# A change to a kernel

A Trainium2 kernel in raw Bass. Each change is traced through the code before it is run; then its result is given, and at the end why.

## The inputs

From the reference program:

~~~python
D_MODEL = 1024
BATCH = 1
SEQ = 512
DEPTH = 1
ROPE_THETA = 500000.0
EPS = 1e-6
Q_BLOCK = 128
NEG = -1e30
MLA_HEADS = 8
MLA_NOPE = 64
MLA_ROPE = 32
MLA_QK = MLA_NOPE + MLA_ROPE
MLA_V = 64
MLA_Q_LORA = 768
MLA_KV_LORA = 256
NSA_HEADS = 8
NSA_KV_GROUPS = 2
NSA_REP = NSA_HEADS // NSA_KV_GROUPS
NSA_HEAD = 64
NSA_ROT = NSA_HEAD // 4
CMP_LEN = 32
CMP_STRIDE = 16
CMP_HIDDEN = 256
SEL_LEN = 64
SEL_TOP = 8
SEL_Q_BLOCK = 64
WINDOW = 256
N_NSA_BRANCH = 3
FORCE_BONUS = 1e4
KV_W = NSA_KV_GROUPS * NSA_HEAD
N_BRANCH = 2
D_FF = -(-8 * D_MODEL // (3 * 256)) * 256
N_MOD = 6
IN_SIZES = (MLA_Q_LORA, MLA_KV_LORA, MLA_ROPE, NSA_HEADS * NSA_HEAD,
            KV_W, KV_W, KV_W, KV_W, KV_W, KV_W,
            NSA_HEADS * N_NSA_BRANCH, D_MODEL, D_MODEL)
D_IN = sum(IN_SIZES)
DEPTH_2 = 2
HEAD_DIM = 64
N_HEADS = D_MODEL // HEAD_DIM
N_HEADS_A = N_HEADS // 4
N_HEADS_B = N_HEADS // 4
N_HEADS_C = N_HEADS - N_HEADS_A - N_HEADS_B
WIDTH_A = N_HEADS_A * HEAD_DIM
def setup_inputs(seed=0):
    out = dict(first_inputs(seed))
    for name, value in second_inputs(seed + 1).items():
        if name != "x":
            out[name + "_2"] = value
    return out
def setup_inputs(seed=0):
    import zlib
    import numpy as np
    out = dict(_drawn_inputs(seed))
    spreads = {}
    factors = {'norm1_gain': 8.0,
     'mla_q_a_gain': 8.0,
     'mla_kv_a_gain': 8.0,
     'mla_q_gain': 8.0,
     'mla_k_gain': 8.0,
     'nsa_q_gain': 8.0,
     'nsa_kc_gain': 8.0,
     'nsa_ks_gain': 8.0,
     'nsa_kw_gain': 8.0,
     'cmp_pos_k': 8.0,
     'cmp_w1_k': 3.048,
     'cmp_w2_k': 3.172,
     'cmp_pos_v': 4.097,
     'norm2_gain': 7.092,
     'g_mix_2': 2.992,
     'lambda_k1_2': 4.108,
     'lambda_q2_2': 2.84,
     'g_diff_2': 42.848,
     'g_ffn_2': 7.945,
     'conv_b_2': 15.498,
     'g_final_2': 22.924}
    for name, (base, spread) in spreads.items():
        noise = np.random.default_rng([zlib.crc32(name.encode()), seed]).standard_normal(out[name].shape)
        drawn = base * np.exp(spread * noise) if base else spread * noise
        out[name] = __import__('jax').numpy.asarray(drawn.astype(out[name].dtype))
    for name, factor in factors.items():
        out[name] = (out[name] * factor).astype(out[name].dtype)
    return out
~~~

## The kernel

This version passes the check below. Parts that the changes do not touch are left out, as marked.

~~~python
import math
from contextlib import ExitStack
import numpy as np
import concourse.bass as bass
from concourse import mybir
D_MODEL, SEQ = 1024, 512
P = 128
KD = D_MODEL // P
TT = SEQ // P
LAYERS = 2
MLA_HEADS, MLA_NOPE, MLA_ROPE, MLA_V = 8, 64, 32, 64
MLA_QK = MLA_NOPE + MLA_ROPE
Q_LORA, KV_LORA = 768, 256
HEADS, GROUPS, HD = 8, 2, 64
# ... lines 15 to 61 left out
def build(nc, xT_d, slabs_d, ada_d, c_d, cols_d, rows_d, consts_d, strips_d, pos_d, cpos_d,
# ... lines 63 to 67 left out
    with ctx:
        def sb(name, shape, dt=f32):
            return ctx.enter_context(nc.sbuf_tensor(name, shape, dt))
        def sem(name):
            return ctx.enter_context(nc.semaphore(name))
# ... lines 73 to 78 left out
        rows = sb("rows", [P, NROW])
        consts = sb("consts", [P, NCONST])
        strip2 = sb("strip2", [P, SEQ])
        mod = sb("mod", [P, N_ADA])
        trig = sb("trig", [P, 2, TT, N_FREQ])
        ctrig = sb("ctrig", [P, 2, ROT // 2])
        posi = sb("posi", [P, 2 * TT + 1], i32)
        stats = sb("stats", [P, 256])
        small = sb("small", [P, 64])
        zero_c = sb("zero_c", [P, 2])
        negmax = sb("negmax", [P, 8])
        rowsum = sb("rowsum", [P, 4, TT])
        arena_at = -(-nc.sbuf_base // 32) * 32
        arena_size = 122880
        sb("arena", [P, arena_size // 4])
        def at(name, offset, shape, dt=f32):
            n = 4 * int(np.prod(shape[1:]))
            assert offset + n <= arena_size, (name, offset + n)
            return nc.alloc_sbuf_tensor_at(name, shape, dt, offset=arena_at + offset)
# ... lines 98 to 166 left out
        z2 = at("z2", 32768, [P, 6, TT, 512])
        t4 = at("t4", 81920, [P, KD + 1, SEQ])
        T2 = at("T2", 0, [P, 16, SEQ])
        T2a = at("T2a", 57344, [P, 8, SEQ])
# ... lines 171 to 176 stand in the diff
        diag = at("diag", 116736, [P, P])
        tok = stats[:, 248:252]
        ratio = stats[:, 252:256]
# ... lines 180 to 182 left out
        PS = ctx.enter_context(nc.psum_tensor("PS", [P, 8, 512], f32))
# ... lines 184 to 192 left out
        ident, mean_w = const("ident"), const("mean")
        causal = const("causal")
        halves, quarters = small[:, 32:34], small[:, 34:38]
# ... lines 196 to 212 left out
        banks_drained, bank_done, bank_free = sem("banks_drained"), sem("bank_done"), sem("bank_free")
# ... lines 214 to 236 left out
        q_taken_act, q_taken_dve = sem("q_taken_act"), sem("q_taken_dve")
        kv_done, kv_taken = sem("kv_done"), sem("kv_taken")
        mla_sq, mla_sum, mla_root, mla_inv = sem("mla_sq"), sem("mla_sum"), sem("mla_root"), sem("mla_inv")
# ... lines 240 to 245 stand in the diff
        probsT_ready, copied_act, copied_dve = sem("probsT_ready"), sem("copied_act"), sem("copied_dve")
        pv_done, out_used = sem("pv_done"), sem("out_used")
        stored = sem("stored")
        block = ctx.enter_context(nc.Block())
        @block.sync
        def _(sp):
# ... lines 252 to 254 left out
            def load_slab(slot, n):
                src = slabs_d[n] if isinstance(n, int) else slabs_d[ds(n, 1)].rearrange("o p f -> (o p) f")
                sp.dma_start(raw[:, slot, :], src).then_inc(slab_loaded[slot], 16)
            def load_ada(slot, n, home):
                sp.dma_start(home[:, slot, :], ada_d[n]).then_inc(ada_loaded[slot], 16)
# ... lines 260 to 267 left out
            for dst, src in ((cols[:], cols_d), (consts[:], consts_d)):
                sp.dma_start(dst, src).then_inc(const_loaded, 16)
# ... lines 270 to 272 left out
            for dst, src in ((rows[:], rows_d.partition_broadcast(P)), (strip2[:], strips_d[0]),
# ... lines 274 to 278 left out
                sp.dma_start(dst, src).then_inc(rest_loaded, 16)
# ... lines 280 to 283 left out
            def some_ada(m0, home, first=None):
                for k in range(KD):
                    if m0 + k >= 2:
                        sp.wait_ge(ada_used, m0 + k - 1)
# ... lines 288 to 312 left out
        def _(pool):
# ... lines 314 to 393 left out
        class Place:
            def __init__(self):
                self.meets = self.slab = self.drain = self.norms = self.bank = 0
# ... lines 397 to 399 left out
        def meeting(name, eng, at_):
            def meet(n=1):
                for _ in range(n):
                    at_.meets += 1
                    eng.drain().then_inc(arrived[name], 1)
                    for other in ("pe", "act", "dve"):
                        eng.wait_ge(arrived[other], at_.meets)
            return meet
        def slab_view(t, slot, k, n):
# ... lines 409 to 415 stand in the diff
                self.scores, self.values, self.sums = [], [], []
                for m, jb in enumerate(jobs):
                    self.sums.append([sum(len(x["q"]) for x in jobs[:m]) + c for c in range(len(jb["q"]))])
                    for j in (3, 0, 2, 1):
# ... lines 420 to 447 stand in the diff
            return j == TT - 1 and len(jb["q"]) == 1
        def key_range(job, j):
            lo = max(0, j - 2) if job["window"] else 0
            return lo, j - lo + 1
        def job(q, k, v, out, strip=None, window=False, coef=None, mode="set", turned_by=None):
            return dict(q=q if isinstance(q, tuple) else (q,), k=k, v=v, out=out, strip=strip, window=window, coef=coef, mode=mode, turned_by=turned_by)
# ... lines 454 to 466 left out
        mla_jobs = [job(mla_q[h], mla_k[h], lambda kb, h=h: kv_x[:, kb, h, MLA_QK:],
                        O_mla[:, :, 64 * h:64 * h + 64], causal, turned_by=h + 1) for h in range(MLA_HEADS)]
        mla_turns = []
        for h in range(MLA_HEADS):
            mla_turns.append((lambda tt, h=h: q_m[:, tt, MLA_QK * h:MLA_QK * h + MLA_QK], mla_q[h]))
            mla_turns.append((lambda tt, h=h: kv_x[:, tt, h, 0:MLA_QK], mla_k[h]))
        MLA_STEP0, MLA_STEPS = 30, 3
        ADA_STEPS = [10 + 3 * k for k in range(KD)] + [35 + 4 * k for k in range(KD)]
# ... lines 475 to 493 stand in the diff
        def apart(n, src, slots, slot0, masks):
            parts = [(slots[:, slot0 + i, :], masks[:, i:i + 1]) for i in range(masks.shape[1])]
            return (src, P, parts, []) if n % 2 == 0 else (src, P, [], parts)
        def turned_counts(items):
            out, a, d = [], 0, 0
            for _, _, acts, dves in items:
                a, d = a + len(acts), d + len(dves)
                out.append((a, d))
            return out
# ... lines 503 to 506 left out
        def nsa_parts(n):
            if n < REP:
                return [(qT_u[:, n, :], -HD ** -0.5)] + [(qT_n[:, 2 * n + g, :], halves[:, g:g + 1])
                                                        for g in range(GROUPS)]
# ... lines 511 to 523 stand in the diff
        c_splits = turn_split(lambda tt, i: z[:, 2, tt, 128 * i:128 * i + 128] if i < 4
                              else z[:, 3, tt, 128 * (i - 4):128 * (i - 4) + 128], c_hi, c_lo, 8,
                              [col("q_a", i) for i in range(6)] + [col("kv_a", i) for i in range(2)])
        om_splits = turn_split(lambda tt, i: O_mla[:, tt, 128 * i:128 * i + 128], OmT_hi, OmT_lo, 4)
        on_splits = turn_split(lambda tt, i: O_nsa[:, tt, 128 * i:128 * i + 128], OnT_hi, OnT_lo, 4)
        o2_splits = turn_split(lambda tt, i: O2[:, tt, 128 * i:128 * i + 128], o_hi, o_lo, 8)
        @block.tensor
        def _(pe):
            at_ = Place()
            meet = meeting("pe", pe, at_)
# ... lines 534 to 558 left out
            def part_waits(n=KD):
                base = at_.part
                at_.part += n
                return lambda k: pe.wait_ge(part_low, base + k + 1)
            def slab_tokens(slot, hi, lo, k0, nk, n, banks, halves, start, stop, ready=None,
                            banks_ready=None, between=None):
# ... lines 565 to 597 left out
            def input_tokens(hi, lo, n_chunks, t):
                low0 = KD * (at_.mixes)
                def ready(k):
# ... lines 601 to 609 left out
                def two(i, first):
# ... lines 611 to 656 left out
            def project_ffn(t, mean):
# ... lines 658 to 662 left out
                def one(slot, n, k0, start, stop):
# ... lines 664 to 672 left out
                base, par = at_.slab, at_.slab % 2
# ... lines 674 to 688 left out
            def gates():
                ready, par = part_waits(), at_.slab % 2
                for q in range(4):
                    if q >= 2:
                        pe.wait_ge(turned_dve, at_.turn_d - (2 if q == 2 else 0))
                    feature_slab_fill((par + q) % 2, q, at_.slab + q, g_hi, g_lo, ready if q == 0 else None)
                for q in range(4):
                    pe.wait_ge(banks_drained, at_.drain + q + 1)
# ... lines 697 to 699 left out
            def ffn_up():
                base, par, drained = at_.slab, at_.slab % 2, at_.ffn
                ready = part_waits()
                def pair(i, half, guarded):
# ... lines 704 to 716 left out
            def turn(items, split=False, bank0=0, ready=None):
                counts = None if split else turned_counts(items)
                for n, it in enumerate(items):
                    src, w = it[0], (P if split else it[1])
                    if ready:
                        ready(n)
                    if n >= 8 and split:
                        pe.wait_ge(turned_dve if n % 2 else turned_act,
                                   (at_.turn_d if n % 2 else at_.turn_a) + (n - 8) // 2 + 1)
                    elif n >= 8:
                        _, _, acts, dves = items[n - 8]
                        if acts:
                            pe.wait_ge(turned_act, at_.turn_a + counts[n - 8][0])
                        if dves:
                            pe.wait_ge(turned_dve, at_.turn_d + counts[n - 8][1])
                    for tt in range(TT):
                        last = nc.tensor.transpose(PS[0:w, (bank0 + n) % 8, 128 * tt:128 * tt + 128], src(tt), ident)
                    last.then_inc(turned, 1)
                at_.turn += len(items)
                at_.turn_a += len(items) if split else counts[-1][0]
                at_.turn_d += len(items) if split else counts[-1][1]
# ... lines 738 to 744 stand in the diff
                for m, j, _ in plan.values:
                    if on_vector(jobs[m], j):
                        d += 1
                        copies.append((copied_dve, d))
                    else:
                        a += 1
                        copies.append((copied_act, a))
# ... lines 752 to 754 left out
                for step in range(plan.steps):
                    if step < n:
                        m, c, j, _ = plan.scores[step]
                        lo, nb = key_range(jobs[m], j)
                        if banks_ready:
                            banks_ready(step)
                        if jobs[m]["turned_by"] and step % TT == 0:
                            pe.wait_ge(mla_act, jobs[m]["turned_by"])
                            pe.wait_ge(mla_dve, jobs[m]["turned_by"])
                        if step >= s_banks:
                            pe.wait_ge(scores_masked, g0 + step - s_banks + 1)
# ... lines 766 to 773 stand in the diff
                        if len(jobs[m]["q"]) == 2:
                            pe.wait_ge(combined, joined[v])
                        else:
                            pe.wait_ge(probs_ready, g0 + i + 1)
                        if v >= PT_BANKS:
                            pe.wait_ge(*copies[v - PT_BANKS])
                        for b in range(nb):
# ... lines 781 to 784 left out
                    for v in plan.pvs.get(step, ()):
                        m, j, _ = plan.values[v]
                        lo, nb = key_range(jobs[m], j)
                        pe.wait_ge(*copies[v])
                        if v % TT == 0 and m >= O_BANKS:
                            pe.wait_ge(out_used, m0 + m - O_BANKS + 1)
# ... lines 791 to 811 left out
            def compress_hidden(kv):
                pe.wait_ge(flat_ready, kv + 1)
                pe.wait_ge(cmpw_loaded[kv], 16)
                pe.wait_ge(banks_drained, 2)
# ... lines 816 to 929 left out
            base = at_.turn_d - KD
            for s in range(N_QB):
                pe.wait_ge(slab_split, at_.slab + 1)
                slab_tokens(at_.slab % 2, c_hi, c_lo, 2 * s, 2, Q_LORA, 4, 2, s == 0, s == N_QB - 1,
                            ready=lambda k: pe.wait_ge(turned_dve, base + k + 1),
                            banks_ready=(lambda tt: pe.wait_ge(turned_dve, base + 2 * tt + 2)) if s == 0 else None)
# ... lines 936 to 976 left out
            def on_bank_ready(n):
                pe.wait_ge(banks_drained, at_.drain - (3 if n < 2 else 2))
            turn(on_splits, split=True, ready=on_bank_ready)
            on_turned = at_.turn_d
            def om_bank_ready(b):
                if b < 4:
                    pe.wait_ge(turned_dve, on_turned - 3 + b)
                else:
                    pe.wait_ge(banks_drained, at_.drain - (1 if b < 6 else 0))
# ... lines 986 to 995 left out
                project_ffn(t, mean)
            mlp(t4)
# ... lines 998 to 1024 stand in the diff
                order = [i for _, i, _ in O2_TURNS] + [3]
                def o2_banks(b):
                    if b < 3:
                        pe.wait_ge(scores_masked, at_.tile)
                    elif b == 3:
                        pe.wait_ge(turned_dve, base + KD)
# ... lines 1031 to 1033 left out
                    else:
                        pe.wait_ge(out_used, m0 + len(two_jobs))
# ... lines 1036 to 1039 left out
                slab_features(at_.slab % 2, 2, 1024, lambda k: o_hi[:, k, :], lambda k: o_lo[:, k, :],
                              lambda b: b, True, False, ready=lambda k: pe.wait_ge(turned_dve, base + order.index(k) + 1),
                              bank_ready=o2_banks, order=(0, 1, 2, 4, 5, 6, 7, 3), after=last_turn)
                at_.slab += 1
                project(o_hi, o_lo, N_WOUT, lambda k: pe.wait_ge(turned_dve, base + order.index(k) + 1),
# ... lines 1045 to 1049 left out
        def _(act):
            at_ = Place()
            meet = meeting("act", act, at_)
# ... lines 1053 to 1076 left out
            def gained(t, hi, gain):
                A(small[:, 8:9], eps_c, ACT.Sqrt)
                for k in range(KD):
                    act.wait_ge(x_ready, at_.x + k + 1)
                    A(PS[:, k, :] if k in (0, 2, 4) else t[:, k, :], xT[:, k, :], ACT.Square).then_inc(sq_ready, 1)
                    A(hi[:, k, :], xT[:, k, :], ACT.Copy, scale=gain[:, k:k + 1]).then_inc(gain_hi, 1)
# ... lines 1083 to 1087 left out
            def evacuate(dst, n_chunks):
                act.wait_ge(tok_inv, at_.mixes)
                with act.Fori(0, n_chunks // 2) as i:
                    for par in (0, 1):
# ... lines 1092 to 1094 left out
                        last.then_inc(banks_drained, 1)
                at_.slab += 2 * n_chunks
            def turn(items):
                for n, (_, w, acts, _) in enumerate(items):
                    if acts:
                        act.wait_ge(turned, at_.turn + n + 1)
                    for dst, scale in acts:
                        A(dst, PS[0:w, n % 8, :], ACT.Copy, scale=scale).then_inc(turned_act, 1)
                at_.turn += len(items)
            def turn_split_high(items, bank0=0):
                for n, (_, hi, lo, gain) in enumerate(items):
                    act.wait_ge(turned, at_.turn + n + 1)
                    A(hi, PS[:, (bank0 + n) % 8, :], ACT.Copy, scale=1.0 if gain is None else gain).then_inc(turned_act, 1)
# ... lines 1108 to 1110 left out
            def attend(jobs, ring, also=None):
                plan = Plan(jobs)
                g0, v0 = at_.tile, at_.value
                n = len(plan.scores)
                for step in range(plan.steps):
                    if step < n:
                        m, c, j, _ = plan.scores[step]
                        _, nb = key_range(jobs[m], j)
# ... lines 1119 to 1125 stand in the diff
                    if also:
                        also(step)
                    for v in plan.turns.get(step, ()):
                        m, j, _ = plan.values[v]
                        if on_vector(jobs[m], j):
                            continue
                        _, nb = key_range(jobs[m], j)
                        act.wait_ge(probsT_ready, v0 + v + 1)
                        if v >= PT_SLOTS:
                            act.wait_ge(pv_done, v0 + v - PT_SLOTS + 1)
                        A(turned_slot(ring, v, 128 * nb), PS[:, S_BANKS + v % PT_BANKS, 0:128 * nb],
                          ACT.Copy).then_inc(copied_act, 1)
                at_.tile += n
                at_.value += len(plan.values)
                at_.map += len(jobs)
# ... lines 1141 to 1149 left out
            def take(c, bank0, n):
                act.wait_ge(slab_used, n)
                A(z[:, c, :, :], PS[:, bank0:bank0 + 4, :], ACT.Copy).then_inc(banks_drained, 1)
# ... lines 1153 to 1159 left out
            A(c_stage[:, :, :, 1, :], staged, ACT.Copy).then_inc(stage_ready, 1)
# ... lines 1161 to 1163 left out
            for n in (0, 2):
                act.wait_ge(cmp_turned, n + 1)
                A(c_kT[:, n, :], PS[:, n, :], ACT.Copy).then_inc(cmp_act, 1)
# ... lines 1167 to 1172 left out
            A(stats[:, 0:40], stats[:, 0:40], ACT.Sqrt, scale=1.0 / HD, bias=eps_c).then_inc(heads_root, 1)
# ... lines 1174 to 1287 left out
            for k in range(KD):
                act.wait_ge(part_ready, at_.part + k + 1)
                A(m_hi[:, k, :], PS[:, k, :] if k < 2 else mrg[:, k, :], ACT.Copy).then_inc(part_hi, 1)
            at_.part += KD
            at_.slab += N_GATE + N_OM + N_ON + N_WOUT
            def mlp(layer):
# ... lines 1294 to 1300 left out
                def one(i, half, b):
# ... lines 1302 to 1318 left out
                    A(a_hi[:, fi, :], g.unsqueeze(1), ACT.Copy).then_inc(act_hi_ready, 1)
# ... lines 1320 to 1327 left out
                if layer is not None:
                    at_.conv += FB
            mlp(None)
            act.dma_start(strip2[:], strips_d[1]).then_inc(strip_loaded, 16)
            for layer in range(LAYERS):
# ... lines 1333 to 1356 stand in the diff
                mlp(layer)
            norm(t3, None)
            meet()
        @block.vector
        def _(dve):
            at_ = Place()
            meet = meeting("dve", dve, at_)
# ... lines 1364 to 1391 left out
            def banks(use):
                for b in range(8):
                    if b < 7:
                        dve.wait_ge(bank_done, at_.bank + b + 1)
# ... lines 1396 to 1399 left out
            def residual(n, t, factor=None, gained=None):
# ... lines 1401 to 1407 left out
                def use(k):
# ... lines 1409 to 1414 left out
                    if k in (3, 5, 7):
                        pair = k - 3
# ... lines 1417 to 1435 left out
            def turn(items):
                for n, (_, w, _, dves) in enumerate(items):
                    if dves:
                        dve.wait_ge(turned, at_.turn + n + 1)
                    for dst, scale in dves:
                        V.tensor_scalar(dst, PS[0:w, n % 8, :], scale, None, ALU.mult).then_inc(turned_dve, 1)
                at_.turn += len(items)
            def turn_split_low(items, bank0=0):
                for n, (_, hi, lo, gain) in enumerate(items):
                    dve.wait_ge(turned_act, at_.turn_a + n + 1)
                    V.scalar_tensor_tensor(out=lo, in0=PS[:, (bank0 + n) % 8, :], scalar=1.0 if gain is None else gain,
                                           in1=hi.bitcast(f32), op0=ALU.mult, op1=ALU.subtract
                                           ).then_inc(turned_dve, 1)
                at_.turn += len(items)
                at_.turn_a += len(items)
            def turn_counted(items):
                turn(items)
                at_.turn_a += turned_counts(items)[-1][0]
# ... lines 1454 to 1481 left out
            def attend(jobs, ring, s_banks=S_BANKS, also=None):
                plan = Plan(jobs)
                g0, v0 = at_.tile, at_.value
                n = len(plan.scores)
                for step in range(plan.steps):
                    if step < n:
# ... lines 1488 to 1505 stand in the diff
                        m, j, _ = plan.values[v]
                        if not on_vector(jobs[m], j):
                            continue
                        _, nb = key_range(jobs[m], j)
                        dve.wait_ge(probsT_ready, v0 + v + 1)
                        if v >= PT_SLOTS:
                            dve.wait_ge(pv_done, v0 + v - PT_SLOTS + 1)
                        V.tensor_copy(turned_slot(ring, v, 128 * nb),
                                      PS[:, S_BANKS + v % PT_BANKS, 0:128 * nb]).then_inc(copied_dve, 1)
                    for v in plan.takes.get(step, ()):
                        if v % TT == TT - 1:
                            m = plan.values[v][0]
                            dve.wait_ge(pv_done, v0 + v + 1)
                            finish(jobs[m], m, plan.sums[m][0] % 4)
# ... lines 1520 to 1532 stand in the diff
                if jb["coef"] is not None:
                    then(V.tensor_tensor(inv, inv, jb["coef"], ALU.mult))
                o = PS[:, 6 + m % O_BANKS, 0:TT * HD].rearrange("p (t d) -> p t d", t=TT)
                by = inv.unsqueeze(2).to_broadcast([P, TT, HD])
                if jb["mode"] == "set":
                    V.tensor_tensor(jb["out"], o, by, ALU.mult)
                    dve.drain().then_inc(out_used, 1)
                else:
                    for tt in range(TT):
                        V.scalar_tensor_tensor(out=jb["out"][:, tt, :], in0=o[:, tt, :], scalar=inv[:, tt:tt + 1],
                                               in1=jb["out"][:, tt, :], op0=ALU.mult, op1=ALU.add)
                    dve.drain().then_inc(out_used, 1)
# ... lines 1545 to 1658 left out
            mn, sums = stats[:, 64:96], stats[:, 96:128]
# ... lines 1660 to 1769 left out
            def mlp(layer):
# ... lines 1771 to 1775 left out
                def one(i, half, b):
# ... lines 1777 to 1820 left out
            for layer in range(LAYERS):
                at_.slab += N_IN2
                drained = N_IN // 2 + 1 + N_GATE + 6 * layer
                for chunk, parts in enumerate((((0, 8, DIFF), (256, 8, DIFF)), ((256, 4, HD),), ((0, 4, HD),),
                                               ((0, 8, HD),), ((0, 8, HD),))):
                    dve.wait_ge(banks_drained, drained + chunk + 1)
# ... lines 1827 to 1833 left out
                    if chunk == 3:
                        for i, (a, b) in enumerate((("lq1", "lk1"), ("lq2", "lk2"))):
                            then(V.tensor_tensor_reduce(out=lam_junk[:], in0=row(a, layer * DIFF, DIFF),
# ... lines 1837 to 1844 stand in the diff
                    dve.wait_ge(strip_loaded, 16)
                def o2_low(n, i):
                    dve.wait_ge(turned_act, at_.turn_a + n + 1)
                    V.tensor_tensor(o2_splits[i][2], PS[:, 3, :], o2_splits[i][1].bitcast(f32), ALU.subtract
                                    ).then_inc(turned_dve, 1)
                def o2_also(step):
                    if step == DIFF_SUM:
                        dve.wait_ge(diff_sq, layer + 1)
                        V.tensor_reduce(out=stats[:, 0:16], in_=sq_2[:].rearrange("p (a d) -> p a d", d=HD), op=ALU.add,
                                        axis=AX.X).then_inc(diff_sum, 1)
                    if step == DIFF_SCALE:
                        dve.wait_ge(diff_root, layer + 1)
                        then(V.reciprocal(stats[:, 0:16], stats[:, 0:16]))
                        then(V.tensor_scalar(stats[:, 0:16], stats[:, 0:16], 1.0 - LAM_INIT[layer], None, ALU.mult))
# ... lines 1859 to 1868 stand in the diff
                residual(N_WOUT, t3)
                mlp(layer)
            norm(t3, None, None, col("final", 0, KD))
            meet()
# ... lines 1873 to 1911 left out
    for layer in range(LAYERS):
# ... lines 1913 to 1957 left out
~~~

## The check

Each version is built for the chip and then run in the instruction-level simulator with its race detector on. The run must end, and the outputs must be finite and agree with the reference within bounds. A version can fail by a data race, a semaphore race, a deadlock, NaN or inf, wrong values, a read of memory that it has not written, or a refusal by the build. The simulator fills memory that was never written with NaN and refuses most reads of bytes that still belong to an earlier tile.

## Change 1, to the kernel above

~~~diff
--- before.py
+++ after.py
@@ -171,6 +171,7 @@
         T2b = aux[:].rearrange("p a (b s) -> p (a b) s", s=SEQ)
         ring_2 = at("ring_2", 81920, [P, 9, SEQ])
         ring_x = at("ring_x", 32768, [P, 4, SEQ])
+        ring_y = at("ring_y", 116736, [P, 3, SEQ])
         rope_2 = at("rope_2", 81920, [P, 4, 512])
         O2 = at("O2", 100352, [P, TT, D_MODEL])
         lam_junk = at("lam_junk", 120832, [P, DIFF])
@@ -240,6 +241,7 @@
         mla_q_ready, mla_k_ready = sem("mla_q_ready"), sem("mla_k_ready")
         mla_turned, mla_act, mla_dve = sem("mla_turned"), sem("mla_act"), sem("mla_dve")
         attended, combined = sem("attended"), sem("combined")
+        lam_ready = sem("lam_ready")
         turned = sem("turned")
         turned_act, turned_dve = sem("turned_act"), sem("turned_dve")
         scores_ready, scores_masked, probs_ready = sem("scores_ready"), sem("scores_masked"), sem("probs_ready")
@@ -409,7 +411,7 @@
             return t[:, slot, 0:k * n].rearrange("p (k n) -> p k n", k=k)
         TURN_LAG, PAIR_LAG, COMBINE_LAG = 3, 5, 2
         S_BANKS, PT_BANKS, O_BANKS = 4, 2, 2
-        M_SLOTS, P_SLOTS, PT_SLOTS = 2, 4, 3
+        M_SLOTS, P_SLOTS, PT_SLOTS, P_PAIRS = 2, 4, 3, 10
         FILL = (6, 1, 1, 1, 1)
         class Plan:
             def __init__(self, jobs):
@@ -420,28 +422,38 @@
                         for c in range(len(jb["q"])):
                             self.scores.append((m, c, j, len(self.values)))
                         self.values.append((m, j, len(self.scores) - 1))
-                n = len(self.scores)
                 self.slots, self.before, last = [], [], {}
+                self.masks, self.masked_before, last_mask = [], [], {}
                 for i, (m, c, j, v) in enumerate(self.scores):
-                    slot = i % (2 * P_SLOTS if len(jobs[m]["q"]) == 2 else P_SLOTS)
+                    pair = len(jobs[m]["q"]) == 2
+                    slot = i % (P_PAIRS if pair else P_SLOTS)
                     self.slots.append(slot)
                     self.before.append(last.get(slot))
                     last[slot] = v
+                    slot = i % (M_SLOTS + 1 if pair else M_SLOTS)
+                    self.masks.append(slot)
+                    self.masked_before.append(last_mask.get(slot))
+                    last_mask[slot] = i
                 self.turns, self.pvs, self.takes, self.joins = {}, {}, {}, {}
                 turn = 0
                 for v, (m, j, i) in enumerate(self.values):
-                    pair = len(jobs[m]["q"]) == 2
-                    turn = max(turn, i + (PAIR_LAG if pair else TURN_LAG))
+                    if len(jobs[m]["q"]) == 2:
+                        i2 = i + (2 if v % 2 == 0 else 0)
+                        turn = max(turn, i2 + PAIR_LAG + v % 2)
+                        if v % 2:
+                            self.joins[i2 + COMBINE_LAG] = v
+                    else:
+                        turn = max(turn, i + TURN_LAG)
                     self.turns.setdefault(turn, []).append(v)
                     self.pvs.setdefault(turn + 2, []).append(v)
                     self.takes.setdefault(turn + 3, []).append(v)
-                    if pair:
-                        self.joins.setdefault(i + COMBINE_LAG, []).append(v)
                 self.steps = turn + 4
-        def masked_slot(ring, u, n):
-            return ring[0][:, u % M_SLOTS, 0:n]
+        def masked_slot(ring, slot, n):
+            return ring[0][:, slot, 0:n] if slot < M_SLOTS else ring[2][:, 0, 0:n]
         def probs_slot(ring, slot, n):
-            return ring[0][:, M_SLOTS + slot, 0:n] if slot < P_SLOTS else ring[1][:, slot - P_SLOTS, 0:n]
+            if slot < P_SLOTS:
+                return ring[0][:, M_SLOTS + slot, 0:n]
+            return ring[1][:, slot - P_SLOTS, 0:n] if slot < 2 * P_SLOTS else ring[2][:, 1 + slot - 2 * P_SLOTS, 0:n]
         def turned_slot(ring, u, n):
             return ring[0][:, M_SLOTS + P_SLOTS + u % PT_SLOTS, 0:n]
         def on_vector(jb, j):
@@ -475,19 +487,20 @@
         mla_step = {MLA_STEP0 + MLA_STEPS * n: n for n in range(2 * MLA_HEADS)}
         two_jobs = []
         for h in range(4):
+            two_jobs.append(job(T2[:, 12 + h, :], T2b[:, h // 2, :],
+                                lambda kb, h=h: z2[:, 2, kb, 256 + 64 * h:320 + 64 * h],
+                                O2[:, :, 512 + 64 * h:576 + 64 * h], causal))
+        for h in range(4):
             two_jobs.append(job((T2a[:, 2 * h, :], T2a[:, 2 * h + 1, :]), T2b[:, 2 + h // 2, :],
                                 lambda kb, h=h: z2[:, 1, kb, 64 * h:64 * h + 64],
                                 O2[:, :, 768 + 64 * h:832 + 64 * h], causal))
-        for h in range(4):
-            two_jobs.append(job(T2[:, 12 + h, :], T2b[:, h // 2, :],
-                                lambda kb, h=h: z2[:, 2, kb, 256 + 64 * h:320 + 64 * h],
-                                O2[:, :, 512 + 64 * h:576 + 64 * h], causal))
         for h in range(8):
             two_jobs.append(job(T2[:, h, :], T2[:, 8 + h // 2, :],
                                 lambda kb, h=h: z2[:, 5, kb, 64 * h:64 * h + 64],
                                 O2[:, :, 64 * h:64 * h + 64], strip2[:]))
-        DIFF_SQ, DIFF_SUM, DIFF_ROOT, DIFF_SCALE = 41, 44, 46, 48
-        O2_TURNS = [(51, 6, 4), (54, 7, 4), (57, 4, 6), (60, 5, 8), (64, 0, 10), (72, 1, 12), (80, 2, 14)]
+        PAIRS_AT = 16
+        DIFF_SQ, DIFF_SUM, DIFF_ROOT, DIFF_SCALE = 58, 60, 62, 64
+        O2_TURNS = [(56, 4, 2), (59, 5, 4), (63, 0, 10), (67, 6, 8), (70, 7, 8), (73, 1, 12), (80, 2, 14)]
         o2_step = {step: n for n, (step, _, _) in enumerate(O2_TURNS)}
         def whole(n, src, w, dst, scale):
             return (src, w, [(dst, scale)], []) if n % 2 == 0 else (src, w, [], [(dst, scale)])
@@ -511,13 +524,16 @@
             return [(kT_n[:, n - REP, :], 1.0)]
         def two_src(chunk, at0):
             return lambda tt: z2[:, chunk, tt, at0:at0 + 128]
-        two_turns = [apart(i, two_src(3, 128 * i), T2, 2 * i, halves) for i in range(4)]
-        two_turns += [whole(i, two_src(4, 128 * i), P, T2[:, 8 + i, :], 1.0) for i in range(4)]
-        two_turns += [apart(i, two_src(1, 256 + 128 * i), T2, 12 + 2 * i, halves) for i in range(2)]
+        two_turns = [apart(i, two_src(1, 256 + 128 * i), T2, 12 + 2 * i, halves) for i in range(2)]
         two_turns += [whole(i, two_src(2, 128 * i), P, T2b[:, i, :], 1.0) for i in range(2)]
+        for i in range(4):
+            two_turns += [apart(i, two_src(3, 128 * i), T2, 2 * i, halves),
+                          whole(i + 1, two_src(4, 128 * i), P, T2[:, 8 + i, :], 1.0)]
         two_turns += [apart(i, two_src(0, 128 * i), T2a, 4 * i, quarters) for i in range(2)]
         two_turns += [whole(i, two_src(0, 256 + 128 * i), P, T2b[:, 2 + i, :], 1.0) for i in range(2)]
-        two_turn_chunk = [3] * 4 + [4] * 4 + [1] * 2 + [2] * 2 + [0] * 4
+        two_turn_chunk = [1, 1, 2, 2] + [3, 4] * 4 + [0] * 4
+        HEAD = 4
+        turn_step = {step: HEAD + n for n, step in enumerate((0, 1, 2, 3, 4, 5, 6, 7, 9, 11, 13, 14))}
         def turn_split(src, hi, lo, n, gains=None):
             return [(lambda tt, i=i: src(tt, i), hi[:, i, :], lo[:, i, :], gains[i] if gains else None)
                     for i in range(n)]
@@ -738,7 +754,7 @@
             def release_clock(n):
                 for _ in range(n):
                     nc.tensor.matmul(PS[:, 7, :], ident, causal, start=True, stop=True)
-            def attend(jobs, ring, s_banks=S_BANKS, banks_ready=None, also=None):
+            def attend(jobs, ring, s_banks=S_BANKS, banks_ready=None, also=None, fill=FILL):
                 plan = Plan(jobs)
                 g0, v0, m0, p0 = at_.tile, at_.value, at_.map, at_.pair
                 copies, a, d, joined = [], at_.acopies, at_.dcopies, []
@@ -766,8 +782,8 @@
                         nc.tensor.matmul(PS[:, step % s_banks, 0:128 * nb], jobs[m]["q"][c][:, 128 * j:128 * j + 128],
                                          jobs[m]["k"][:, 128 * lo:128 * (lo + nb)], start=True, stop=True
                                          ).then_inc(scores_ready, 1)
-                    if TURN_LAG <= step < TURN_LAG + len(FILL):
-                        release_clock(FILL[step - TURN_LAG])
+                    if TURN_LAG <= step < TURN_LAG + len(fill):
+                        release_clock(fill[step - TURN_LAG])
                     for v in plan.turns.get(step, ()):
                         m, j, i = plan.values[v]
                         lo, nb = key_range(jobs[m], j)
@@ -998,27 +1014,45 @@
             for layer in range(LAYERS):
                 input_tokens(f_hi, f_lo, 6, t4)
                 at_.x += KD
-                def two_ready(n):
+                counts = turned_counts(two_turns)
+                turn0, a0, d0 = at_.turn, at_.turn_a, at_.turn_d
+                def two_turned(n):
+                    pe.wait_ge(turned_act, a0 + counts[n - 1][0])
+                    pe.wait_ge(turned_dve, d0 + counts[n - 1][1])
+                def two_transpose(n, bank):
                     pe.wait_ge(rotated, 5 * layer + two_turn_chunk[n] + 1)
-                    if n in (0, 4):
-                        pe.wait_ge(banks_drained, at_.drain - (1 if n == 0 else 0))
-                turn(two_turns, ready=two_ready)
-                meet()
+                    for tt in range(TT):
+                        last = nc.tensor.transpose(PS[:, bank, 128 * tt:128 * tt + 128], two_turns[n][0](tt), ident)
+                    last.then_inc(turned, 1)
+                pe.wait_ge(banks_drained, at_.drain - 1)
+                for n in range(HEAD):
+                    two_transpose(n, n)
+                at_.turn += len(two_turns)
+                at_.turn_a, at_.turn_d = a0 + counts[-1][0], d0 + counts[-1][1]
+                def two_operands(step):
+                    if step == 0:
+                        two_turned(HEAD)
+                    if step == TURN_LAG:
+                        pe.wait_ge(banks_drained, at_.drain)
+                    if step == PAIRS_AT:
+                        two_turned(len(two_turns))
                 m0, base, act0 = at_.map, at_.turn_d, at_.turn_a
                 def o2_transpose(n):
                     _, i, maps = O2_TURNS[n] if n < KD - 1 else (0, 3, 16)
                     pe.wait_ge(out_used, m0 + maps)
-                    if i == 6:
+                    if i >= 6:
                         pe.wait_ge(diff_ready, layer + 1)
-                    if n > 0:
-                        pe.wait_ge(turned_dve, base + n)
+                    pe.wait_ge(turned_dve, base + n)
                     for tt in range(TT):
                         last = nc.tensor.transpose(PS[:, 3, 128 * tt:128 * tt + 128], o2_splits[i][0](tt), ident)
                     last.then_inc(turned, 1)
                 def o2_also(step):
+                    if step in turn_step:
+                        two_turned(turn_step[step])
+                        two_transpose(turn_step[step], 3)
                     if step in o2_step:
                         o2_transpose(o2_step[step])
-                attend(two_jobs, (ring_2, ring_x), s_banks=3, also=o2_also)
+                attend(two_jobs, (ring_2, ring_x, ring_y), s_banks=3, banks_ready=two_operands, also=o2_also, fill=())
                 at_.turn += KD
                 at_.turn_a += KD
                 at_.turn_d += KD
@@ -1119,7 +1153,8 @@
                         act.wait_ge(scores_masked, g0 + step + 1)
                         if plan.before[step] is not None:
                             act.wait_ge(probsT_ready, v0 + plan.before[step] + 1)
-                        A(probs_slot(ring, plan.slots[step], 128 * nb), masked_slot(ring, step, 128 * nb), ACT.Exp,
+                        A(probs_slot(ring, plan.slots[step], 128 * nb),
+                          masked_slot(ring, plan.masks[step], 128 * nb), ACT.Exp,
                           scale=-1.0,
                           bias=negmax[:, step % 8:step % 8 + 1],
                           accum_out=rowsum[:, plan.sums[m][c] % 4, j:j + 1]).then_inc(probs_ready, 1)
@@ -1333,24 +1368,34 @@
                 gained(t4, f_hi, col("mix", layer * KD, KD))
                 evacuate(lambda c, tt: z2[:, ds(c, 1), tt, :], 6)
                 act.wait_ge(lam_summed, layer + 1)
-                A(small[:, 4:6], small[:, 4:6], ACT.Exp)
-                turn(two_turns)
-                meet()
+                A(small[:, 4:6], small[:, 4:6], ACT.Exp).then_inc(lam_ready, 1)
+                turn0 = at_.turn
+                def two_taken(n):
+                    _, _, acts, _ = two_turns[n]
+                    if acts:
+                        act.wait_ge(turned, turn0 + n + 1)
+                    for dst, scale in acts:
+                        A(dst, PS[:, n if n < HEAD else 3, :], ACT.Copy, scale=scale).then_inc(turned_act, 1)
+                for n in range(HEAD):
+                    two_taken(n)
+                at_.turn += len(two_turns)
                 m0 = at_.map
                 def o2_high(n, i):
                     act.wait_ge(turned, at_.turn + n + 1)
                     A(o2_splits[i][1], PS[:, 3, :], ACT.Copy).then_inc(turned_act, 1)
                 def o2_also(step):
                     if step == DIFF_SQ:
-                        act.wait_ge(out_used, m0 + 4)
+                        act.wait_ge(out_used, m0 + 8)
                         A(sq_2[:], O2[:, :, 768:1024], ACT.Square).then_inc(diff_sq, 1)
                     if step == DIFF_ROOT:
                         act.wait_ge(diff_sum, layer + 1)
                         A(stats[:, 0:16], stats[:, 0:16], ACT.Sqrt, scale=1.0 / HD, bias=eps_c).then_inc(diff_root, 1)
+                    if step - 1 in turn_step:
+                        two_taken(turn_step[step - 1])
                     if step - 1 in o2_step:
                         n = o2_step[step - 1]
                         o2_high(n, O2_TURNS[n][1])
-                attend(two_jobs, (ring_2, ring_x), also=o2_also)
+                attend(two_jobs, (ring_2, ring_x, ring_y), also=o2_also)
                 o2_high(KD - 1, 3)
                 at_.turn += KD
                 at_.slab += N_WOUT
@@ -1488,18 +1533,17 @@
                         m, c, j, _ = plan.scores[step]
                         _, nb = key_range(jobs[m], j)
                         dve.wait_ge(scores_ready, g0 + step + 1)
-                        if step >= M_SLOTS:
-                            dve.wait_ge(probs_ready, g0 + step - M_SLOTS + 1)
-                        V.tensor_tensor_reduce(out=masked_slot(ring, step, 128 * nb),
+                        if plan.masked_before[step] is not None:
+                            dve.wait_ge(probs_ready, g0 + plan.masked_before[step] + 1)
+                        V.tensor_tensor_reduce(out=masked_slot(ring, plan.masks[step], 128 * nb),
                                                in0=PS[:, step % s_banks, 0:128 * nb],
                                                in1=jobs[m]["strip"][:, SEQ - 128 * nb:SEQ], scale=1.0, scalar=NEG,
                                                op0=ALU.add, op1=ALU.min,
                                                accum_out=negmax[:, step % 8:step % 8 + 1]).then_inc(scores_masked, 1)
-                    for v in plan.joins.get(step, ()):
-                        m, j, i = plan.values[v]
-                        _, nb = key_range(jobs[m], j)
-                        dve.wait_ge(probs_ready, g0 + i + 1)
-                        join(ring, plan, m, j, i, nb)
+                    if step in plan.joins:
+                        v = plan.joins[step]
+                        dve.wait_ge(probs_ready, g0 + plan.values[v][2] + 1)
+                        join(ring, plan, jobs, v)
                     if also:
                         also(step)
                     for v in plan.turns.get(step, ()):
@@ -1520,13 +1564,20 @@
                 at_.tile += n
                 at_.value += len(plan.values)
                 at_.map += len(jobs)
-            def join(ring, plan, m, j, i, nb):
-                one, two = (rowsum[:, plan.sums[m][c] % 4, j:j + 1] for c in (0, 1))
-                r = ratio[:, i % 4:i % 4 + 1]
+            def join(ring, plan, jobs, v):
+                m = plan.values[v][0]
+                sel = slice(0, 4, 3) if v % 4 == 1 else slice(1, 3)
+                one, two = (rowsum[:, plan.sums[m][c] % 4, sel] for c in (0, 1))
+                r = ratio[:, v % 4 - 1:v % 4 + 1]
                 then(V.reciprocal(r, two))
                 then(V.scalar_tensor_tensor(out=r, in0=r, scalar=lam_c, in1=one, op0=ALU.mult, op1=ALU.mult))
-                a, b = (probs_slot(ring, plan.slots[i - 1 + c], 128 * nb) for c in (0, 1))
-                V.scalar_tensor_tensor(out=b, in0=b, scalar=r, in1=a, op0=ALU.mult, op1=ALU.add).then_inc(combined, 1)
+                for u in (v - 1, v):
+                    _, j, i = plan.values[u]
+                    _, nb = key_range(jobs[m], j)
+                    a, b = (probs_slot(ring, plan.slots[i - 1 + c], 128 * nb) for c in (0, 1))
+                    by = r[:, 1:2] if j > 1 else r[:, 0:1]
+                    V.scalar_tensor_tensor(out=b, in0=b, scalar=by, in1=a, op0=ALU.mult, op1=ALU.add
+                                           ).then_inc(combined, 1)
             def finish(jb, m, of):
                 inv = stats[:, 216 + 4 * (m % 2):220 + 4 * (m % 2)]
                 then(V.reciprocal(inv, rowsum[:, of, :]))
@@ -1837,8 +1888,20 @@
                                                         in1=row(b, layer * DIFF, DIFF), scale=1.0, scalar=0.0,
                                                         op0=ALU.mult, op1=ALU.add, accum_out=small[:, 4 + i:5 + i]))
                         dve.drain().then_inc(lam_summed, 1)
-                turn_counted(two_turns)
-                meet()
+                counts = turned_counts(two_turns)
+                turn0 = at_.turn
+                def two_taken(n):
+                    _, _, _, dves = two_turns[n]
+                    if dves:
+                        dve.wait_ge(turned, turn0 + n + 1)
+                    for dst, scale in dves:
+                        V.tensor_scalar(dst, PS[:, n if n < HEAD else 3, :], scale, None, ALU.mult
+                                        ).then_inc(turned_dve, 1)
+                for n in range(HEAD):
+                    two_taken(n)
+                at_.turn += len(two_turns)
+                at_.turn_a += counts[-1][0]
+                dve.wait_ge(lam_ready, layer + 1)
                 then(V.tensor_tensor(lam_c, small[:, 5:6], small[:, 4:5], ALU.subtract))
                 then(V.tensor_scalar(lam_c, lam_c, LAM_INIT[layer], None, ALU.subtract))
                 if layer == 0:
@@ -1859,10 +1922,12 @@
                         scale_heads(O2[:, :, 768:1024].rearrange("p t (h d) -> p t h d", d=HD), stats[:, 0:16],
                                     row("diff", layer * HD, HD))
                         dve.drain().then_inc(diff_ready, 1)
+                    if step - 1 in turn_step:
+                        two_taken(turn_step[step - 1])
                     if step - 2 in o2_step:
                         n = o2_step[step - 2]
                         o2_low(n, O2_TURNS[n][1])
-                attend(two_jobs, (ring_2, ring_x), s_banks=3, also=o2_also)
+                attend(two_jobs, (ring_2, ring_x, ring_y), s_banks=3, also=o2_also)
                 o2_low(KD - 1, 3)
                 at_.turn += KD
                 at_.turn_a += KD
~~~

### Trace

**1. The diff in order.**
- `ring_y` is added at arena offset 116736, shape [P,3,SEQ]. Semaphore `lam_ready` is added.
- `P_PAIRS` = 10. Pair slots become `i % 10`, mask slots become `i % 3` for pairs, and `masked_before` is new. Pairs of values now share one join and turn later.
- `two_jobs` is reordered: 4 singles, 4 pairs, 8 singles. The DIFF steps and `O2_TURNS` move.
- `two_turns` is reordered: 4 head items use banks 0..3, and 12 more use bank 3 inside attend. One `meet()` call per layer goes on each engine.
- PE gets `two_operands` as `banks_ready`, and `fill=()`.
- ACT gets `two_taken`, slot lookup by plan and `lam_ready`. DVE gets `two_taken`, `masked_before` and a two-column join.

**2. Arena space.** `ring_y` takes 3·512·4 = 6144 bytes, and 116736 + 6144 = 122880 = `arena_size`, so the assert holds exactly. `O2` ends at 100352 + 16384 = 116736, so the two only touch. `lam_junk` (120832) lies in `ring_y[:,2]`, which is probs slot 9. DVE writes it before `lam_summed`, ACT waits on `lam_summed` before attend, and only ACT writes slot 9. That overlap is ordered.

**3. Are the turned operands safe over z2?** `T2a` (57344..73728) covers z2 chunks 3 and 4, and `ring_x` (32768..40960) covers chunk 0. Chunk 3 and 4 transposes are items 4..11. Items 12 and 13 write `T2a` only after `turned` counts them. The skill page on TensorE says MATMULs complete in program order, and a transpose is a MATMUL, so the earlier reads are finished. `ring_x` is used only by pairs, from score 16. There PE waits `two_turned(len(two_turns))`, so chunk 0 has been transposed. Both overlaps are closed.

**4. PSUM banks at the start.** Head transposes use banks 0..3 after `banks_drained >= at_.drain - 1`. Step 0 waits `two_turned(4)` before score bank 0. Bank 3 is rewritten at step 0 after the same wait. Banks 4 and 5 are first written by turns at steps 3 and 4, after `banks_drained >= at_.drain`. With `fill=()` no clock matmul touches bank 7. Nothing is open here.

**5. Do the in-attend transposes lock up?** At PE step 1, item 5 waits for item 4 to be taken, which ACT and DVE do in `also(1)`. They must first pass score 1. The PE body prints scores, turns and pvs without a gap before the scores, so `also` comes after the score is issued. DVE mask 1 has no predecessor, so both takers arrive. At step 4, ACT's exp waits for value 0's transpose, issued at PE step 3 before that step's `also`. This chain progresses.

**6. `lam_ready` and join arithmetic.** ACT's Exp increments `lam_ready` and DVE waits `layer + 1`; one increment per layer matches. For the j order (3,0,2,1), v%4 = 1 selects columns 0 and 3, and v%4 = 3 selects 1 and 2. `ratio` columns 0:2 or 2:4 match, and `j > 1` picks the second. The indices agree.

**7. The plan, first and middle trips.** Scores: singles are i = 0..15 (v 0..15), pairs are i = 16..47 (v 16..31, i = 17 + 2(v−16)), last singles are i = 48..79 (v 32..63).
Value 16 has i = 17, i2 = 19, turn 24. Value 17 has i = 19, turn 25, and the join at step 21. Slots 6,7 of value 16 return at i = 26,27, and slots 8,9 of value 17 at 28,29. The transposes at 24 and 25 precede those exps. The pair section sustains itself. Mask slots also work: i = 17 takes new slot 2, and i = 48 takes slot 0, whose last user is 45.

**8. The plan, pairs back to singles.** `turn` never decreases:
- v=28: i=41, i2=43, turn 48. v=29: turn 49.
- v=30: i=45, i2=47, turn 47+5 = 52.
- v=31: i=47, turn 47+6 = 53.
- v=32: i=48, turn max(53, 51) = 53. v=33 and v=34: also 53.

Probs slots of the last singles are `i % 4`. Score 48 takes slot 0 with v=32, and score 52 takes slot 0 again, so `before[52]` = 32. Does the transpose of value 32 come before ACT needs it?

ACT step 52 has `act.wait_ge(probsT_ready, v0 + plan.before[step] + 1)`, that is v0 + 33, before exp 52. Only after it does the same step run `plan.turns.get(52)`, which holds v=30. That value is a pair, so `on_vector` is false (`len(jb["q"]) == 1` fails), and ACT copies it with `.then_inc(copied_act, 1)`.

PE step 53 turns v=31, then v=32. For v=32, `pe.wait_ge(*copies[v - PT_BANKS])` is `copies[30]`, whose entry is `(copied_act, a)` counting value 30. So:
- ACT exp 52 waits for PE's transpose of value 32.
- PE's transpose of value 32 waits for ACT's copy of value 30.
- ACT's copy of value 30 follows exp 52 on ACT.

**9. Can anything break that cycle?** `copied_act` is incremented only by ACT copies in order, and the copy of v=30 cannot be placed earlier than step 52. Could another engine or earlier user satisfy the wait? `probsT_ready` is counted per value, so v0 + 33 needs value 32 itself. PE reaches the wait: score 53 needs only mask 50, and value 31 needs `copies[29]`, made at ACT step 49. No alternative path appears.

The old order as a comparison: old pairs ended at i = 31, value 15 turned at 36, value 16 (i = 32) turned at 36, and exp 36 waited for value 16. Value 16 needed `copies[14]`, with value 14 turned at 34, so ACT had already copied it. The old plan progressed. The extra lag, with even values held to their partner, moved `copies[30]` to the same ACT step as the exp.

**10. The late steps.** O2 turns at 56 and after, and the DIFF steps at 58..64, are past step 53 and are not reached. The added DVE join also needs nothing from steps after 49. They cannot fail first.

**11. Weighing.** Space, overlaps, banks and lambda ordering hold in the printed lines. The certain fault is the circular wait at ACT step 52 / PE step 53 in the first layer's second-block attend, independent of timing. The forecast is a deadlock: ACT held on `probsT_ready` for value 32, PE held on `copied_act` for value 30, and DVE starved behind them.

Verdict before the run: it deadlocks (chance of passing: 4 in 100).

### Result

The version failed with a data race.

~~~text
RaceCondition: Single-core race (core 0)
WRITE(rowsum) without proper synchronization with prior op READ(rowsum) which is DVE instruction #842, but this WRITE is only synchronized with DVE instructions through #841.
Prior Instruction I-12951 : DVE Reciprocal wait:S[pv_done]>=116 out=[dt.float32@stats_set+216:[[256, 128], [1, 4]]] in=[dt.float32@rowsum_set:[[16, 128], [1, 4]]] 
Current Instruction I-10120 : ACT Activation wait:S[probsT_ready]>=116 out=[dt.float32@ring_2_111_set+2048:[[4608, 128], [1, 512]], dt.float32@rowsum_set+3:[[16, 128], [1, 1]]] in=[dt.float32@ring_y_113_set:[[1536, 128], [1, 512]], dt.float32@negmax_set:[[8, 128], [1, 1]], -1, 0] func=ActivationFunctionType.Exp  update:S[probs_ready]++1
~~~

## Trying a fix

The ACT write to `rowsum+3` waits for `probsT_ready` 116, the DVE reciprocal for `pv_done` 116. With v0 = 96, both name value 19. The write is exp 32 (job 6, sums 8, row 0); the read is job 4's `finish` (sums 4, same row). `turn = max(turn, i2 + PAIR_LAG + v % 2)` turns value 19 at 23 + 6 = 29, so its take falls in step 32, after DVE mask 32, which releases exp 32. Job 7's take at 56 meets exp 56 likewise. The same lag gives trace step 8's cycle: value 30 turns at 52, value 32 at 53. A repair must finish each pair job before mask i+9 and turn value 30 by 51. `PAIR_LAG` 4 supplies both without extra row sums or probability slots.

~~~diff
--- before.py
+++ after.py
@@ -410,5 +410,5 @@
         def slab_view(t, slot, k, n):
             return t[:, slot, 0:k * n].rearrange("p (k n) -> p k n", k=k)
-        TURN_LAG, PAIR_LAG, COMBINE_LAG = 3, 5, 2
+        TURN_LAG, PAIR_LAG, COMBINE_LAG = 3, 4, 2
         S_BANKS, PT_BANKS, O_BANKS = 4, 2, 2
         M_SLOTS, P_SLOTS, PT_SLOTS, P_PAIRS = 2, 4, 3, 10
~~~

Pair takes move to 31, 39, 47 and 55, each before the mask that releases the next writer of its row sums. Value 30 is copied at ACT step 51, so value 32 can be transposed at PE step 52. Value 33's copy then waits for value 30's product at PE step 53, which needs only value 32's DVE copy. Joins still precede turns by two steps. Left-out aliases such as `diag` under `ring_y`, and layer 1, remain the risk. Chance of passing: 80 in 100.

The patched version passed the check.

The pass shows that the check finds no race or deadlock in the patched version, which was not run on a chip. The patch cures both faults and gives up one step of slack between join and turn. "needs only value 32's DVE copy" is false: that product also waits for `copies[30]` through `pe.wait_ge(*copies[v])`. "by two steps" holds for even values; odd ones have three. "A repair must" is too strict: more row sums, or a wait of ACT on DVE's last read, could order the race, and more probability slots could break the cycle. The risk named for `diag` guessed at left-out uses.

## Why change 1 failed

The rule for the race: a row of `rowsum` may be rewritten only after its last read, and of ACT's waits before exp 32 the one that reaches furthest into DVE's order is the one on `scores_masked`. The read must therefore stand before that mask in DVE's order. Before the change, value 3 turned at 7+5 = 12 and was taken at 15, before mask 16.

The rule for the deadlock: no wait may need work that stands after it on its own engine through another engine's wait. The rules come from the code and the message. The Trainium skill's architecture page calls unsynchronised access between engines a real hazard, so a chip could divide by a wrong sum (not run).

The trace in hindsight. Step 6 stopped short. It rightly matched the columns in `slice(0, 4, 3)` and closed with "The indices agree", never asking when row `plan.sums[m][c] % 4` is reused. Step 7's "The pair section sustains itself" is false for the row sums: it checked only probs and mask slots.

Step 2's "only ACT writes slot 9" is also false: `join` writes `b` there from DVE, harmlessly. Step 5 names ACT and DVE as takers of item 4, but `apart(0, ...)` gives all its parts to ACT; its conclusion stands.

Step 8's cycle survives a recount, though no run reached it. Step 11's forecast of a deadlock as the outcome was wrong, since the race at step 32 comes before it. A second cycle was missed: value 35 at step 54 waits for `copies[33]`, and that copy waits for value 30's product, later in the same PE step. The patched version has neither: value 32 turns at 52 with value 30 copied at 51, and value 30's product moves to step 53, before value 35's turn at 54.

To carry over. When a change delays a consumer by a step or reorders jobs, recompute for every rotating buffer, small statistics rows included, the step of the last read against the step of the next write. If both fall in one step, check which instruction comes first on the engine whose semaphore is meant to order them.
